# A change to a kernel

A Trainium2 kernel in raw Bass. Each change is traced through the code before it is run; then its result is given, and at the end why.

## The inputs

From the reference program:

~~~python
D_MODEL = 2048
BATCH = 1
SEQ = 256
DEPTH = 1
DEC_BATCH = 8
DEC_SEQ = 4
PAST_LEN = 2048
PAGE_SIZE = 128
HG_HEADS = 16
HG_DK = 128
HG_DV = 128
HG_CHUNK = 32
GDN_QK_HEADS = 16
GDN_V_HEADS = 32
GDN_DK = 128
GDN_DV = 128
GDN_CHUNK = 64
CONV_W = 4
D_FF = 4 * D_MODEL
NORM_EPS = 1e-6
HG_W = HG_HEADS * HG_DK
HG_VW = HG_HEADS * HG_DV
GDN_QK_W = GDN_QK_HEADS * GDN_DK
GDN_V_W = GDN_V_HEADS * GDN_DV
CONV_CH = 2 * GDN_QK_W + GDN_V_W
GDN_SCALE = GDN_DK ** -0.5
IN_SPLITS = (HG_W, HG_W, HG_VW, HG_VW, GDN_QK_W, GDN_QK_W, GDN_V_W, GDN_V_W, GDN_V_HEADS, GDN_V_HEADS, D_MODEL, D_MODEL)
N_IN = 4 * HG_W + 2 * GDN_QK_W + 2 * GDN_V_W + 2 * GDN_V_HEADS + 2 * D_MODEL
kernel_name = "hybrid_hgrn2_gdn_decoder_step"
_drawn_inputs = setup_inputs
def setup_inputs(seed: int = 0) -> dict:
    key = jax.random.key(seed)
    ks = jax.random.split(key, 24)
    f32 = jnp.float32
    def nrm(k, shape, scale):
        return jax.random.normal(k, shape, f32) * scale
    dt = jnp.exp(jax.random.uniform(ks[14], (DEPTH, GDN_V_HEADS), f32, math.log(1e-3), math.log(1e-1)))
    return {
        "x_prompt": nrm(ks[0], (BATCH, SEQ, D_MODEL), 1.0),
        "x_sample": nrm(ks[1], (DEC_BATCH, DEC_SEQ, D_MODEL), 1.0),
        "state_hgrn": nrm(ks[2], (DEPTH, DEC_BATCH, HG_HEADS, HG_DK, HG_DV), 0.5),
        "state_gdn": nrm(ks[3], (DEPTH, DEC_BATCH, GDN_V_HEADS, GDN_DK, GDN_DV), 0.1),
        "cache_conv": nrm(ks[4], (DEPTH, DEC_BATCH, CONV_W - 1, CONV_CH), 1.0),
        "c_prompt": nrm(ks[5], (BATCH, D_MODEL), 1.0),
        "c_sample": nrm(ks[6], (DEC_BATCH, D_MODEL), 1.0),
        "lb_logits": nrm(ks[7], (DEPTH + 1, HG_W), 0.1),
        "w_ada": nrm(ks[8], (DEPTH, D_MODEL, 6 * D_MODEL), 0.5 * D_MODEL ** -0.5),
        "b_ada": nrm(ks[9], (DEPTH, 6 * D_MODEL), 0.02),
        "norm_g": 1.0 + nrm(ks[10], (DEPTH, 4, D_MODEL), 0.02),
        "w_in": nrm(ks[11], (DEPTH, D_MODEL, N_IN), D_MODEL ** -0.5),
        "conv_w": nrm(ks[12], (DEPTH, CONV_W, CONV_CH), CONV_W ** -0.5),
        "A_log": jnp.log(jax.random.uniform(ks[13], (DEPTH, GDN_V_HEADS), f32, 1.0, 16.0)),
        "dt_bias": dt + jnp.log(-jnp.expm1(-dt)),
        "hg_norm_g": 1.0 + nrm(ks[15], (DEPTH, HG_DV), 0.02),
        "gdn_norm_g": 1.0 + nrm(ks[16], (DEPTH, GDN_DV), 0.02),
        "w_out_hg": nrm(ks[17], (DEPTH, HG_VW, D_MODEL), HG_VW ** -0.5),
        "w_out_gdn": nrm(ks[18], (DEPTH, GDN_V_W, D_MODEL), GDN_V_W ** -0.5),
        "w_o": nrm(ks[19], (DEPTH, D_MODEL, D_MODEL), D_MODEL ** -0.5),
        "w_up": nrm(ks[20], (DEPTH, D_MODEL, D_FF), D_MODEL ** -0.5),
        "w_down": nrm(ks[21], (DEPTH, D_FF, D_MODEL), D_FF ** -0.5),
    }
def setup_inputs(seed=0):
    import zlib
    import numpy as np
    out = dict(_drawn_inputs(seed))
    spreads = {}
    factors = {}
    for name, (base, spread) in spreads.items():
        noise = np.random.default_rng([zlib.crc32(name.encode()), seed]).standard_normal(out[name].shape)
        drawn = base * np.exp(spread * noise) if base else spread * noise
        out[name] = jnp.asarray(drawn.astype(out[name].dtype))
    for name, factor in factors.items():
        out[name] = (out[name] * factor).astype(out[name].dtype)
    return out
~~~

## The kernel

This version passes the check below. Parts that the changes do not touch are left out, as marked.

~~~python
from contextlib import ExitStack
import concourse.bass as bass
from concourse import mybir
F32 = mybir.dt.float32
F32R = mybir.dt.float32r
ALU = mybir.AluOpType
ACT = mybir.ActivationFunctionType
TABLE_SET = "natural_log_exp_and_others"
P = 128
RAW = 8
SPLIT = 4
PK = 4
# ... lines 13 to 40 left out
EARLIER = 16
# ... lines 42 to 46 left out
class At:
    def __init__(self, slab, n=0, slabs=0, before=0, mixed=False):
        self.slab0, self.n, self.slabs, self.mixed = slab, n, slabs, mixed
        self.piece0 = 4 * slab + before
        self.pieces = MIXED_PIECES if mixed else 4 * slabs
    def piece(self, k, q):
# ... lines 53 to 62 left out
    def slot(self, k, ring):
        return (self.piece0 + k) % ring
# ... lines 65 to 68 left out
    def drained(self, slab):
        return (self.slab0 + slab) // 2 + self.n * (self.slabs // 2)
def hybrid_layer(nc, x_prompt, x_sample, state_hgrn, state_gdn, cache_conv, c_prompt, c_sample, lb_logits,
# ... lines 72 to 74 left out
    TP, D = x_prompt.shape[1:]
    NB, TS = x_sample.shape[:2]
    NS = NB * TS
    T = TP + NS
    KT = D // P
    HH = state_hgrn.shape[2]
    GH = state_gdn.shape[2]
    GJ = GH // 2
    HC, GC = 32, 64
# ... lines 84 to 88 left out
    NC = 1 + NB
# ... lines 90 to 104 left out
    S_BG = 0
# ... lines 106 to 109 left out
    S_WA = S_GA1 + KT - 4
    S_G0 = S_WA + KT
    S_G1 = S_G0 + 6
    HALF = GJ // 2
    S_WB1 = S_G1 + 6 * HALF
# ... lines 115 to 118 left out
    S_WO = S_WB2 + KT
# ... lines 120 to 122 left out
    ADA_BLOCKS = 2 * D // AW
    MIXED = (S_WA, S_WB1, S_WB2, S_WO)
    MIXED_BLOCKS = KT // MIXED_SLABS
    def pos(slab, n=0, slabs=0, mixed=False):
        before = sum(16 * MIXED_BLOCKS for stage in MIXED if stage + KT <= slab)
        return At(slab, n, slabs, before, mixed)
    ADA_PARTS = 8 * ADA_BLOCKS
    ADA_LOADS = 16 * ADA_PARTS // (RAW // 2)
    with ExitStack() as ctx:
        def scoped(stack):
            def sb(name, shape, dt=F32):
                return stack.enter_context(nc.sbuf_tensor(name, shape, dt))
            return sb
        sb = scoped(ctx)
        sg = {n: ctx.enter_context(nc.semaphore(n)) for n in SIGNALS}
        sg.update({later: sg[earlier] for later, earlier in COUNTS_ON.items()})
        assert EARLIER == HH == KT
        raw_in = [ctx.enter_context(nc.semaphore(f"raw_in{i}")) for i in range(RAW // 2)]
# ... lines 141 to 145 left out
        ahi = sb("ahi", [P, KT, T], F32R)
        alo = sb("alo", [P, KT, T], F32R)
        ohi = sb("ohi", [P, KT, T], F32R)
        olo = sb("olo", [P, KT, T], F32R)
# ... lines 150 to 164 left out
        tab = sb("tab", [P, GH, 31])
        with ExitStack() as front:
# ... lines 167 to 177 left out
            with ExitStack() as part:
                sb = scoped(part)
                xtok = sb("xtok", [P, 2, D])
                xs = sb("xs", [P, D])
# ... lines 182 to 190 left out
                atmp = sb("atmp", [P, 2, T])
            with ExitStack() as part:
# ... lines 193 to 199 left out
                htok = sb("h_tok", [P, 4, P])
# ... lines 201 to 208 left out
        UW = 3 + TP + NB * (3 + TS)
        CW = UW - 3
        with ExitStack() as part:
            sb = scoped(part)
            gU = sb("g_U", [P, 4, UW])
            gca = sb("g_ca", [P, UW])
            gce = sb("g_ce", [P, UW])
            gC = sb("g_C", [P, 4, T])
            gz = sb("g_z", [P, 2, T])
            gcc = sb("g_cc", [P, 4, P])
            gtail = sb("g_tail", [P, 4, 27])
            gtq = sb("g_tq", [P, 3, P])
            gtk = sb("g_tk", [P, 3, P])
            gbv = sb("g_bv", [P, 3, 2, P])
            gbek = sb("g_bek", [P, 3, 2, P])
            gkl = sb("g_kl", [P, 2, 2, 2, P])
            gkls = sb("g_kls", [P, 2, P])
            gqp = sb("g_qp", [P, 3, 2, P])
# ... lines 227 to 232 left out
            gA = sb("g_A", [P, 4, P])
# ... lines 234 to 239 left out
            gats = sb("g_ats", [P, 2, NS])
# ... lines 241 to 243 left out
            gUs = sb("g_Us", [P, 2, NS])
# ... lines 245 to 249 left out
            gvns = sb("g_vns", [P, 2, P])
            with ExitStack() as rows_out:
                gto = scoped(rows_out)("g_to", [27, 4, P])
            gvX = sb("g_vX", [P, NB, P])
# ... lines 254 to 260 left out
            gss = sb("g_ss", [P, 3, 3, 2])
        with ExitStack() as part:
# ... lines 263 to 271 left out
            with ExitStack() as merged:
                sb = scoped(merged)
                mhi = sb("mhi", [P, KT, T], F32R)
                mlo = sb("mlo", [P, KT, T], F32R)
# ... lines 276 to 278 left out
        block = ctx.enter_context(nc.Block())
        def halves(ap):
            return ap[:, 0:TP], ap[:, TP:T].rearrange("p (b t) -> p b t", t=TS)
        def loop(eng, body, slab, slabs, count, apart=0):
            for n in range(apart):
                body(pos(slab, n, slabs), n)
            with eng.Fori(apart, count) as n:
                body(pos(slab, n, slabs), n)
        def mixed_loop(eng, body, slab, apart=0):
            for n in range(apart):
# ... lines 289 to 295 stand in the diff
        def repeat(eng, body, count):
            body(0)
            with eng.Fori(1, count) as n:
# ... lines 299 to 302 left out
        @block.sync
        def _(sp):
            def ada(c, l):
                column = (c // 2 + (c % 2) * (KT // 4)) * AW
                if 8 * c + l >= 4:
                    sp.wait_ge(sg["ada_used"], 8 * c + l - 3)
# ... lines 309 to 324 left out
            sp.dma_start(xs[0:NS, :], x_sample.rearrange("b t d -> (b t) d")).then_inc(sg["x_in"], 16)
            for c in range(ADA_BLOCKS):
                for l in range(4 if c == 0 else 0, 8):
                    ada(c, l)
# ... lines 329 to 335 stand in the diff
                for h in range(2):
                    piece = at.piece(k, 2 * h)
                    pair_free(at, piece)
                    s = at.slot(piece, RAW)
                    k0 = row + 8 * h
                    sp.dma_start(raw[:, s:s + 2].rearrange("p a k c -> p (a k) c"),
                                 weights[:, bass.ds(k0, 8) if not isinstance(k0, int) else slice(k0, k0 + 8),
                                         bass.ds(col, P)]).then_inc(raw_in[s // 2], 16)
                    for i in at.ada_after(k, h)[::2]:
                        piece = at.ada_piece(k, h, i)
                        pair_free(at, piece)
                        s = at.slot(piece, RAW)
                        sp.dma_start(raw[:, s:s + 2].rearrange("p a k c -> p a (k c)"),
                                     wada[:, i:i + 2, bass.ds(block * AW, AW)]).then_inc(raw_in[s // 2], 16)
# ... lines 350 to 361 left out
            def mixed(weights, row):
                def body(at, n):
                    for k in range(MIXED_SLABS):
                        slab(at, k, weights, row, k * P + n * (MIXED_SLABS * P), mixed_block(at.slab0, n))
                return body
# ... lines 367 to 405 left out
            sp.wait_ge(sg["h_stored"], 32 * HH)
# ... lines 407 to 413 left out
        def _(pe):
# ... lines 415 to 431 left out
            def x_turn(group):
                pe.wait_ge(sg["x_scaled"], 1)
                pe.wait_ge(sg["vec_made"], 1)
                for j in range(4 * group, 4 * group + 4):
                    if group > 0:
                        pe.wait_ge(sg["a_tmp"], j - 3)
# ... lines 438 to 440 left out
                    turn(bank[:, TP:TP + P], xs[:, j * P:(j + 1) * P], ident[:, :]).then_inc(sg["x_turned"], 1)
            pe.wait_ge(sg["cs_made"], 1)
            for c in range(ADA_BLOCKS):
                if c > 1:
                    pe.wait_ge(sg["ada_rows"], c - 1)
                for l in range(8):
# ... lines 447 to 450 left out
                    last.then_inc(sg["ada_used"], 1)
# ... lines 452 to 457 left out
            def products(at, k, hi, lo, between=None, ready=None, block=None):
                bank = acc[at.bank(k)]
                pe.wait_ge(sg[f"acc_free{at.bank(k)}"], at.drained(k))
# ... lines 461 to 467 stand in the diff
                            between(8 * k + 2 * q + r // 2)
                        if block is not None and (k, q, r) == (MIXED_SLABS - 1, 3, 1):
                            pe.wait_ge(sg["ada_rows"], block + 1)
                        if block is not None and (k, q, r) == (MIXED_SLABS - 1, 3, 2):
                            mod_turn(at.slab0)
                        kt = PK * q + r
                        mm(bank[:, 0:T], whi[:, s, r, :], hi[:, kt, :], start=(kt == 0), stop=False, skip_group_check=True)
                        mm(bank[:, 0:T], whi[:, s, r, :], lo[:, kt, :], start=False, stop=False, skip_group_check=True)
                        last = mm(bank[:, 0:T], wlo[:, s, r, :], hi[:, kt, :], start=False, stop=(kt == KT - 1), skip_group_check=True)
                    last.then_inc(sg["piece_used"], 1)
                    if q % 2 == 1:
                        for i in at.ada_after(k, q // 2):
                            mod_product(at, at.ada_piece(k, q // 2, i), i)
            def mod_product(at, piece, kt):
                pe.wait_ge(sg["lo_made"], at.pieces_before(piece) + 1)
                s = at.slot(piece, SPLIT)
                mm(R[4][0:2 * NC, :], cs2[:, kt, :], whi[:, s].rearrange("p k c -> p (k c)"), start=(kt == 0), stop=False)
                mm(R[4][0:2 * NC, :], cs2[:, kt, :], wlo[:, s].rearrange("p k c -> p (k c)"), start=False,
                   stop=(kt == KT - 1)).then_inc(sg["piece_used"], 1)
            def mod_turn(slab):
# ... lines 488 to 497 stand in the diff
                    pe.wait_ge(sg["bg_made"], 1)
                    for a in range(3):
                        rows_ = P if a < 2 else NS
                        last = turn(R[4][0:rows_, 64 * a:64 * a + 64], bg[:, 0, a * P:a * P + rows_], ident[0:64, 0:64])
# ... lines 502 to 512 left out
            def hgrn_steps(s, n):
# ... lines 514 to 536 left out
                if s == 15:
# ... lines 538 to 541 left out
                    for a in range(2):
                        mm(R[7][:, a * P:(a + 1) * P], htok[:, 2 + a, :], hAT[:, a * P:(a + 1) * P], start=(a == 0), stop=False,
# ... lines 544 to 549 left out
                        last = mm(R[7][:, TP + b * TS:TP + (b + 1) * TS], hS0[:, b, :], hX[:, 2, TP + b * TS:TP + (b + 1) * TS],
                                  start=False, stop=(b == NB - 1), skip_group_check=True)
                    last.then_inc(sg["h_o"], 1)
# ... lines 553 to 559 stand in the diff
            pe.wait_ge(sg["cs_made"], 2)
            def hgrn_body(at, n):
                for k in range(4):
                    products(at, k, ahi, alo, lambda s: hgrn_steps(s, n))
            loop(pe, hgrn_body, S_H1, 4, HH - 1, apart=1)
            for k in range(4):
                products(pos(S_GA0), k, ahi, alo, lambda s: hgrn_steps(s, HH - 1))
            def plain(hi, lo):
# ... lines 568 to 572 left out
            pe.wait_ge(sg["h_ohi"], HH)
            pe.wait_ge(sg["h_olo"], HH)
# ... lines 575 to 597 left out
            def delta_second(s, n, halos):
# ... lines 599 to 723 left out
                if s in WS:
# ... lines 725 to 728 left out
                    rows_ = slice(0, GC if c == 2 else P)
# ... lines 730 to 752 left out
            pe.wait_ge(sg["h_rs"], HH)
            pe.wait_ge(sg["h_t1"], HH)
            pe.wait_ge(sg["h_new"], 8 * HH)
            pe.wait_ge(sg["h_step"], 8 * HH)
            pe.wait_ge(sg["g_zero"], 1)
            for k in range(6):
                products(pos(S_G0), k, ahi, alo, lambda s: delta_first(s, 0))
            def delta_body(first):
                def body(at, n):
                    def between(s):
                        delta_first(s, n + first + 1) if s < 40 else None
                        delta_second(s, n + first, n + first + 2)
                        delta_first(s, n + first + 1) if s >= 40 else None
                    for k in range(6):
# ... lines 767 to 775 stand in the diff
                products(pos(S_GB0), k, ahi, alo, lambda s: delta_second(s, GJ - 1, GJ))
            loop(pe, plain(ahi, alo), S_GB1, 2, (KT - 6) // 2)
# ... lines 778 to 785 stand in the diff
            sum_channels(1)
            pe.wait_ge(sg["w_xin"], 32)
            for j in range(KT):
# ... lines 789 to 791 left out
                turn(R[3 + j % 2][:, TP:T], xin[0:NS, 2, j * P:(j + 1) * P], ident[0:NS, 0:NS]).then_inc(sg["w_xturned"], 1)
            sum_channels(2)
            with pe.Fori(0, FG) as g:
# ... lines 795 to 806 stand in the diff
                    pe.wait_ge(sg["w_h"], KT + 2 * n + k + 1)
                    pe.wait_ge(sg["y_out"], 2 * n)
                    for a in range(2):
# ... lines 810 to 815 left out
        @block.scalar
        def _(act):
# ... lines 818 to 824 left out
            def ada_out(c):
                act.wait_ge(sg["ada_used"], 8 * c + 8)
                if c > 1:
                    act.wait_ge(sg["ada_turned"], c - 1)
                f(modrow[:, c % 2, :], acc[c % 2][0:NC, :], ACT.Copy).then_inc(sg["ada_rows"], 1)
            def a_out(group):
                for j in range(4 * group, 4 * group + 4):
                    act.wait_ge(sg["a_tmp"], j + 1)
                    f(ahi[:, j, :], atmp[:, j % 2, :], ACT.Copy).then_inc(sg["a_hi"], 1)
# ... lines 834 to 839 left out
            f(xjunk[0:NS, :], xs[0:NS, :], ACT.Square, accum_out=xss[0:NS, 0, 2:3]).then_inc(sg["pro_act"], 1)
# ... lines 841 to 845 left out
            f(cs2[:, :, 0:NC], cst[:, :, :], ACT.Copy).then_inc(sg["c_exp"], 1)
# ... lines 847 to 851 left out
            def split_hi(at, k):
                k += AHEAD
                s, r = at.slot(k, SPLIT), at.slot(k, RAW)
                act.wait_ge(raw_in[r // 2], ADA_LOADS + at.loads_done(k))
                act.wait_ge(sg["piece_used"], atleast0(at.pieces_before(k) - SPLIT + 1))
                f(whi[:, s], raw[:, r], ACT.Copy).then_inc(sg["hi_made"], 1)
            def slab_done(at, k):
                act.wait_ge(sg["piece_used"], at.slab_end(k))
            def mod_out(at, k, q):
                if at.mixed and (k, q) == (MIXED_SLABS - 1, 2):
                    act.wait_ge(sg["piece_used"], at.pieces_before(at.piece(k, q)))
                    f(mod_rows[at.slab0][:, 0:AW], R[4][0:2 * NC, :], ACT.Copy).then_inc(sg["ada_rows"], 1)
            def slab_hi(at, k):
                for q in range(4):
                    split_hi(at, at.piece(k, q))
                    mod_out(at, k, q)
                    if q % 2 == 1:
                        for i in at.ada_after(k, q // 2):
# ... lines 870 to 877 stand in the diff
                    f(bg[0:GH, 1, :], acc[0][0:GH, 0:T], ACT.Exp, scale=-1.0).then_inc(sg["beta_exp"], 1)
                if s == 3:
# ... lines 880 to 897 left out
            def hgrn_own(at, s, i):
                if s == 8:
                    slab_done(at, 0)
                    act.wait_ge(sg[f"acc_free{at.bank(1)}"], at.drained(1))
                    f(he[:, :], acc[at.bank(0)][:, 0:T], ACT.Exp, scale=-1.0).then_inc(sg["h_qexp"], 1)
                    sigmoid(he[:, :], he[:, :], (sg["h_qexp"], i + 1), (sg["h_qden"], i + 1), sg["h_qrec"])
                if s == 16:
                    slab_done(at, 1)
                    act.wait_ge(sg[f"acc_free{at.bank(0)}"], at.drained(0) + 1)
                    f(he[:, :], acc[at.bank(1)][:, 0:T], ACT.Exp,
                      scale=-1.0).then_inc(sg[f"acc_free{at.bank(1)}"], 1)
                    sigmoid(he[:, :], he[:, :], (sg[f"acc_free{at.bank(1)}"], at.drained(1) + 1), (sg["h_fden"], i + 1),
# ... lines 910 to 931 left out
            def hgrn_prev(s, n):
# ... lines 933 to 947 left out
                if s == 23:
                    act.wait_ge(sg["h_out"], n + 1)
                    f(ohi[:, n, :] if isinstance(n, int) else ohi[:, bass.ds(n, 1), :].squeeze(1), hof[:, :], ACT.Copy).then_inc(sg["h_ohi"], 1)
# ... lines 951 to 961 left out
            def gate(at, k, g, pairs):
# ... lines 963 to 967 left out
                sigmoid(pa[:, k % 2, :], pb[:, k % 2, :], (sg[f"acc_free{at.bank(k)}"], at.drained(k) + 1),
# ... lines 969 to 986 left out
            def delta_own(at, s, j):
# ... lines 988 to 1010 left out
                if s == 43:
                    act.wait_ge(sg["g_turned"], j + 1)
                    for a in range(3):
                        m = P if a < 2 else NS
                        for k in range(2):
                            last = f(gqT[0:m, 0:P], (R[2], R[3], R[5])[a][0:m, k * P:(k + 1) * P], ACT.Square,
                                     accum_out=gss[0:m, 0, a, k:k + 1]).then_inc(sg["g_ss"], 1)
                            act.wait_ge(sg["g_ss"], EARLIER + 6 * j + 2 * a + k + 1)
                    f(gss[:, 1], gss[:, 0], ACT.Ln, bias=eps[:, :]).then_inc(sg["g_ssln"], 1)
                    act.wait_ge(sg["g_ssln"], EARLIER + j + 1)
                    f(gss[:, 2], gss[:, 1], ACT.Exp, scale=-0.5).then_inc(sg["g_rs"], 1)
# ... lines 1022 to 1044 left out
            def delta_prev(s, n, slot):
# ... lines 1046 to 1078 left out
                if s == 17:
                    act.wait_ge(sg["g_vtt"], n + 1)
                    f(gvns[0:NS, :, :], R[5][0:NS, 0:2 * P].rearrange("p (e v) -> p e v", v=P), ACT.Copy).then_inc(sg["g_vns"], 1)
# ... lines 1082 to 1098 left out
                if s == 44:
                    act.wait_ge(sg["g_oss"], n + 1)
                    act.wait_ge(sg["g_olo"], n)
# ... lines 1102 to 1105 left out
                if s == 47:
                    act.wait_ge(sg["g_out"], EARLIER + n + 1)
                    f(ohi[:, bass.ds(2 * slot, 2), :] if not isinstance(slot, int) else ohi[:, 2 * slot:2 * slot + 2, :],
                      gn2[:, :, :], ACT.Copy).then_inc(sg["g_ohi"], 1)
# ... lines 1110 to 1116 left out
            act.wait_ge(sg["g_zero"], 1)
# ... lines 1118 to 1136 left out
            def both(at, n):
                for k in range(MIXED_SLABS):
                    slab_hi(at, k)
                    act.wait_ge(sg["t_s3"], MIXED_SLABS * n + k + 1)
                    f(block_of(mhi, 2 * n, k), tt[:, k % 2, :], ACT.Copy).then_inc(sg["m_hi"], 1)
            mixed_loop(act, both, S_WB2)
            def mixed(at, n):
                for k in range(MIXED_SLABS):
                    slab_hi(at, k)
                    slab_done(at, k)
                    act.wait_ge(sg["w_sum"], atleast0(MIXED_SLABS * n + k - 1))
                    f(block_of(mix, 2 * n, k), acc[at.bank(k)][:, 0:T], ACT.Copy)
                    f(tt[:, k % 2, :], acc[at.bank(k)][:, 0:T], ACT.Square).then_inc(sg[f"acc_free{at.bank(k)}"], 1)
# ... lines 1150 to 1164 left out
            with act.Fori(0, KT // 2) as n:
                for k in range(2):
                    act.wait_ge(sg["b_tmp"], EARLIER + 2 * n + k + 1)
                    f(block_of(ahi, n, k), tin[:, k, 1, :], ACT.Copy).then_inc(sg["b_hi"], 1)
            def up(g):
                with act.Fori(0, KT // 2) as n:
                    at = pos(S_FF, n + g * KT, 2)
                    for k in range(2):
# ... lines 1173 to 1177 left out
                        f(block_of(ohi, n, k), tu[:, k, :], ACT.Copy).then_inc(sg["f_hi"], 1)
# ... lines 1179 to 1184 left out
            with act.Fori(0, KT // 2) as n:
                at = pos(S_FF, n + FG * KT - KT // 2, 2)
                for k in range(2):
                    slab_hi(at, k)
                    act.wait_ge(sg[f"acc_free{at.bank(k)}"], at.drained(k) + 1)
# ... lines 1190 to 1199 left out
        @block.vector
        def _(dve):
            ts, tt_, stt, rec = nc.vector.tensor_scalar, nc.vector.tensor_tensor, nc.vector.scalar_tensor_tensor, nc.vector.reciprocal
            copy = nc.vector.tensor_copy
            MUL, ADD, SUB = ALU.mult, ALU.add, ALU.subtract
            steps = [0]
            def step(ins):
                steps[0] += 1
                ins.then_inc(sg["pro_dve"], 1)
# ... lines 1209 to 1223 stand in the diff
            l0, l1 = vec[:, 0, 4 * KT:5 * KT], vec[:, 0, 5 * KT:6 * KT]
            step(tt_(lbx[:, 4, :], l0, l1, ALU.max))
            step(tt_(lbx[:, 0, :], l0, lbx[:, 4, :], SUB))
            tt_(lbx[:, 1, :], l1, lbx[:, 4, :], SUB).then_inc(sg["lb_diff"], 1)
# ... lines 1228 to 1235 left out
            ts(xs[0:NS, :], xs[0:NS, :], xss[0:NS, 2, 2:3], None, MUL).then_inc(sg["x_scaled"], 1)
            dve.wait_ge(sg["c_exp"], 2)
            tt_(cs2[:, :, NC:2 * NC], cst[:, :, :], cs2[:, :, 0:NC].bitcast(F32), SUB).then_inc(sg["cs_made"], 1)
            def ada_add(c):
                j = 4 * (c // 2) + (c % 2) * KT
                dve.wait_ge(sg["ada_turned"], c + 1)
                tt_(mod1[:, j:j + 4, :], R[6 + c % 2][:, 0:4 * NC].rearrange("p (q v) -> p q v", v=NC),
                    vec[:, 1, j:j + 4].unsqueeze(2).to_broadcast([P, 4, NC]), ADD).then_inc(sg["ada_free"], 1)
# ... lines 1244 to 1251 left out
            def mods(j):
                return lambda part: mod1[:, j, 0:1] if part == 0 else mod1[:, j, 1:NC].unsqueeze(2).to_broadcast([P, NB, TS])
            def a_tiles(group):
                j0 = 4 * group
                m = mod1[:, KT + j0:KT + j0 + 4, :]
                step(ts(m, m, 1.0, None, ADD))
# ... lines 1258 to 1268 stand in the diff
                a_tiles(group)
            ada_add(ADA_BLOCKS - 2)
            def split_lo(at, k):
                k += AHEAD
                s, r = at.slot(k, SPLIT), at.slot(k, RAW)
                dve.wait_ge(sg["hi_made"], at.pieces_before(k) + 1)
                dve.wait_ge(sg["piece_used"], atleast0(at.pieces_before(k) - SPLIT + 1))
                tt_(wlo[:, s], raw[:, r], whi[:, s].bitcast(F32), SUB).then_inc(sg["lo_made"], 1)
# ... lines 1277 to 1282 left out
            def mod_add(at, n):
# ... lines 1284 to 1288 left out
                tt_(m, both_[:, :, 0, :], bias.unsqueeze(2).to_broadcast([P, 4, NC]), ADD).then_inc(sg["ada_free"], 1)
                dve.wait_ge(sg["ada_free"], 2 * b - ADA_BLOCKS + 1)
                tt_(m, m, both_[:, :, 1, :], ADD).then_inc(sg["ada_free"], 1)
            def mod_scaled(stage, j, g, plus_one):
                done = mixed_block(stage, MIXED_BLOCKS)
# ... lines 1294 to 1297 left out
                step(tt_(m, m, vec[:, 0, g * KT:(g + 1) * KT].unsqueeze(2).to_broadcast([P, KT, NC]), MUL))
            def drained(at, k):
                dve.wait_ge(sg[f"acc_free{at.bank(k)}"], at.drained(k) + 1)
            for k in range(AHEAD):
                split_lo(pos(S_BG), k - AHEAD)
# ... lines 1303 to 1308 stand in the diff
                last = nc.vector.memset(htoks[rows_, :, :], 0.0)
            last.then_inc(sg["tab_made"], 1)
            lo_, hi2 = slice(0, GH), slice(GH, 2 * GH)
            def bg_steps(s):
# ... lines 1313 to 1351 left out
                if s == 31:
                    copy(tab[:, :, 15:27], bgs[:, 192:576].rearrange("p (c h) -> p h c", h=GH)).then_inc(sg["tab_made"], 1)
# ... lines 1354 to 1362 left out
            def hgrn_own(at, s, i):
                if s == 9:
                    dve.wait_ge(sg["h_decayed_p"], i)
                    silu(at, 0, i, "q", hq[:, :])
                    copy(hsc[:, :], lbt[:, i, :] if isinstance(i, int) else lbt[:, bass.ds(i, 1), :].squeeze(1)).then_inc(sg["h_sc"], 1)
                if s == 17:
                    drained(at, 1)
# ... lines 1370 to 1392 left out
            def hgrn_prev(at, s, n):
# ... lines 1394 to 1399 left out
                if s == 10:
                    dve.wait_ge(sg["h_ds"], n + 1)
                    dve.wait_ge(sg["h_o"], n)
                    dve.wait_ge(sg["h_stored"], 32 * n)
# ... lines 1404 to 1416 left out
                if s == 21:
# ... lines 1418 to 1421 left out
                    dve.wait_ge(sg[f"acc_free{at.bank(1)}"], at.drained(1))
                    tt_(hof[:, :], ht1[:, :], hsg[:, :], MUL).then_inc(sg["h_out"], 1)
                if s == 24:
# ... lines 1425 to 1427 left out
                    tt_(o_, hof[:, :], h_.bitcast(F32), SUB).then_inc(sg["h_olo"], 1)
# ... lines 1429 to 1438 left out
            loop(dve, lambda at, n: hgrn(at, n + 1, n), S_H1, 4, HH - 1, apart=1)
            for s in range(33):
                if s % 2 == 0 and s < 32:
                    split_lo(pos(S_GA0), s // 2)
                hgrn_prev(pos(S_GA0), s, HH - 1)
            def only_lo(at, n):
# ... lines 1445 to 1453 stand in the diff
                    dve.wait_ge(sg[f"t_in{k % 2}"], 16 * m + 16)
# ... lines 1455 to 1480 stand in the diff
                if s == 5:
                    dve.wait_ge(sg["g_halo_turned"], j + 1)
                    copy(sample_of(gU[:, :, :], 0)[:, :, :, 0:3], R[7][:, :].rearrange("p (c r) -> p c r", c=4)[:, :, 0:24].rearrange("p c (b s) -> p c b s", s=3)
                         ).then_inc(sg["g_halo"], 1)
                if s in (10, 18, 26, 34):
                    k = (s - 10) // 8
                    drained(at, k)
# ... lines 1488 to 1492 left out
                    ts(gca[:, 0:CW], gU[:, k, 0:CW], gcw[:, k, 0:1], None, MUL).then_inc(sg["g_part"], 1)
# ... lines 1494 to 1510 left out
                if s == 41:
# ... lines 1512 to 1514 left out
                    copy(gsc[:, :, :], head(tab, 2 * j, 2)).then_inc(sg["g_sc"], 1)
# ... lines 1516 to 1529 left out
                if s in (42, 48):
# ... lines 1531 to 1536 left out
                    drained(at, 4 + k)
# ... lines 1538 to 1543 left out
            def delta_prev(s, n, slot):
# ... lines 1545 to 1559 left out
                if s == 7:
                    dve.wait_ge(sg["g_l1"], EARLIER + n + 1)
                    tt_(gUi[:, :, :], ident[:, :].unsqueeze(1).to_broadcast([P, 4, P]), R[2][:, :].rearrange("p (q s) -> p q s", s=P), SUB)
                    tt_(gUs[0:NS, :, :], ident[0:NS, 0:NS].unsqueeze(1).to_broadcast([NS, 2, NS]),
                        R[4][0:NS, 0:2 * NS].rearrange("p (e s) -> p e s", s=NS), SUB).then_inc(sg["g_u1"], 1)
# ... lines 1565 to 1569 left out
                if s in UT:
# ... lines 1571 to 1577 left out
                    tt_(gUi[:, :, :], gUi[:, :, :], R[2][:, :].rearrange("p (q s) -> p q s", s=P), SUB).then_inc(sg["g_unew"], 1)
# ... lines 1579 to 1609 left out
                if s == 46:
                    dve.wait_ge(sg["g_ors"], n + 1)
                    dve.wait_ge(sg["g_ohi"], n)
# ... lines 1613 to 1617 left out
                if s == 47:
                    dve.wait_ge(sg["g_ohi"], n + 1)
                    tt_(head(olo, 2 * slot, 2), gn2[:, :, :], head(ohi, 2 * slot, 2).bitcast(F32), SUB).then_inc(sg["g_olo"], 1)
# ... lines 1621 to 1627 left out
            dve.wait_ge(sg["g_zero"], 1)
# ... lines 1629 to 1644 left out
            def both(at, n):
                for k in range(MIXED_SLABS):
# ... lines 1647 to 1653 left out
                    drained(at, k)
# ... lines 1655 to 1658 left out
                    tt_(block_of(mlo, 2 * n, k), tt[:, e, :], block_of(mhi, 2 * n, k).bitcast(F32), SUB).then_inc(sg["m_lo"], 1)
# ... lines 1660 to 1670 left out
            def mixed(at, n):
                for k in range(MIXED_SLABS):
                    slab_lo(at, k)
                    if k == MIXED_SLABS - 1:
                        mod_add(at, n)
                    drained(at, k)
                    add_square(MIXED_SLABS * n + k, k % 2)
# ... lines 1678 to 1705 left out
            def add_pair(before, n):
                for k in range(2):
                    dve.wait_ge(sg["w_hsq"], before - KT + 2 * n + k + 1)
# ... lines 1709 to 1714 left out
            def feed_lo(n):
                for k in range(2):
                    dve.wait_ge(sg["b_hi"], 2 * n + k + 1)
                    tt_(block_of(alo, n, k), tin[:, k, 1, :], block_of(ahi, n, k).bitcast(F32), SUB).then_inc(sg["b_lo"], 1)
            def feed_input(n):
# ... lines 1720 to 1722 left out
                if not (isinstance(n, int) and n == 0):
                    feed_lo(n - 1)
                    dve.wait_ge(sg["b_lo"], 2 * n)
# ... lines 1726 to 1739 left out
            def up(g):
                with dve.Fori(0, KT // 2) as n:
                    at = pos(S_FF, n + g * KT, 2)
                    for k in range(2):
                        slab_lo(at, k)
                        drained(at, k)
                        m = g * KT + 2 * n
                        dve.wait_ge(sg["f_lo"], EARLIER + m)
# ... lines 1748 to 1750 left out
                        tt_(block_of(olo, n, k), tu[:, k, :], block_of(ohi, n, k).bitcast(F32), SUB).then_inc(sg["f_lo"], 1)
            def down(at, n, k):
                slab_lo(at, k)
                dve.wait_ge(sg["piece_used"], at.slab_end(k))
                dve.wait_ge(sg[f"acc_free{at.bank(k)}"], at.drained(k))
# ... lines 1756 to 1789 left out
        def _(pool):
            pt, ps = nc.gpsimd.tensor_tensor, nc.gpsimd.tensor_scalar
            MUL, SUB = ALU.mult, ALU.subtract
# ... lines 1793 to 1848 left out
            def decayed(i):
# ... lines 1850 to 1852 left out
                pt(hX[:, 2, :], hq[:, :], hE[:, 2, :], MUL)
                pt(hX[:, 3, :], hk[:, :], hE[:, 3, :], MUL).then_inc(sg["h_decayed_p"], 1)
            def store(n):
                pool.wait_ge(sg["h_new"], 8 * (n + 1))
                out = hg_prompt[0, 0].rearrange("h d v -> d h v")
# ... lines 1858 to 1863 stand in the diff
            def hgrn(n):
                spread(n)
# ... lines 1866 to 1868 left out
            repeat(pool, hgrn, HH - 1)
            spread(HH - 1)
            store(HH - 1)
# ... lines 1872 to 1883 left out
            def load_gate(j, k):
                pool.dma_start(pa[:, k, :], scratch(gate_d, j)).then_inc(sg[f"t_in{k}"], 16)
            for k in range(2):
                pool.wait_ge(sg[f"acc_free{pos(S_WA).bank(k)}"], pos(S_WA).drained(k))
                load_gate(k, k)
            with pool.Fori(1, KT // 2) as n:
                at = pos(S_WA, n, 2)
                for k in range(2):
                    pool.wait_ge(sg[f"acc_free{at.bank(k)}"], at.drained(k))
                    save(merged_d, 2 * n - 2 + k, k)
                    load_gate(2 * n + k, k)
            for k in range(2):
                at = pos(S_WA + KT - 2)
                pool.wait_ge(sg[f"acc_free{at.bank(k)}"], at.drained(k) + 1)
# ... lines 1898 to 1921 left out
            def own(j):
# ... lines 1923 to 1945 left out
                scaled(gkls[0:NS], NS, 2, 8).then_inc(sg["g_tokd"], 1)
# ... lines 1947 to 1959 left out
            def prev(n, between=None, cache=False):
# ... lines 1961 to 1965 left out
                pt(gTs[:, :, :], ident[0:NS, 0:NS].unsqueeze(1).to_broadcast([NS, 2, NS]), glevs[:, 0], SUB).then_inc(sg["g_t1"], 1)
# ... lines 1967 to 1971 left out
                pt(gats[0:NS, :, :], gGRs[:, 1], gQKms[:, :].unsqueeze(1).to_broadcast([NS, 2, NS]), MUL).then_inc(sg["g_attn"], 1)
# ... lines 1973 to 1981 left out
                for e in range(2):
                    pt(gS0[:, e], gS0[:, e], gsc[:, e, 19:27].unsqueeze(2).to_broadcast([P, NB, P]), MUL).then_inc(sg["g_sdec"], 1)
# ... lines 1984 to 1999 left out
            pool.wait_ge(sg["g_zero"], 1)
# ... lines 2001 to 2013 left out
            with pool.Fori(0, KT // 2) as n:
                at = pos(S_WB1, n, 2)
                for k in range(2):
                    pool.wait_ge(sg[f"acc_free{at.bank(k)}"], at.drained(k) + 1)
# ... lines 2018 to 2036 left out
            pool.wait_ge(sg["g_olo"], GJ)
# ... lines 2038 to 2068 left out
~~~

## The check

Each version is built for the chip and then run in the instruction-level simulator with its race detector on. The run must end, and the outputs must be finite and agree with the reference within bounds. A version can fail by a data race, a semaphore race, a deadlock, NaN or inf, wrong values, a read of memory that it has not written, or a refusal by the build. The simulator fills memory that was never written with NaN and refuses most reads of bytes that still belong to an earlier tile.

## Change 1, to the kernel above

~~~diff
--- before.py
+++ after.py
@@ -289,7 +289,7 @@
                 body(pos(slab, n, MIXED_SLABS, True), n)
             with eng.Fori(apart, MIXED_BLOCKS) as n:
                 body(pos(slab, n, MIXED_SLABS, True), n)
-        mod_rows = {S_WA: htok[0:2 * NC].rearrange("p a c -> p (a c)"), S_WB1: gA[0:2 * NC].rearrange("p a c -> p (a c)"),
+        mod_rows = {S_WA: gC[0:2 * NC].rearrange("p a c -> p (a c)"), S_WB1: gA[0:2 * NC].rearrange("p a c -> p (a c)"),
                     S_WB2: ytok[0:2 * NC].rearrange("p k a c -> p (k a c)"), S_WO: ytok[0:2 * NC].rearrange("p k a c -> p (k a c)")}
         def mixed_block(slab, n):
             return ADA_BLOCKS + MIXED.index(slab) * MIXED_BLOCKS + n
@@ -329,7 +329,7 @@
             def pair_free(at, piece):
                 free = at.pieces_before(piece) - 6
                 if isinstance(free, int) and free <= 0:
-                    sp.wait_ge(sg["ada_used"], ADA_PARTS)
+                    sp.wait_ge(sg["ada_used"], ADA_PARTS - RAW // 2 + at.slot(piece, RAW) // 2 + 1)
                 else:
                     sp.wait_ge(sg["lo_made"], free)
             def slab(at, k, weights, row, col, block=None):
@@ -461,7 +461,8 @@
                 for q in range(4):
                     pe.wait_ge(sg["lo_made"], at.pieces_before(at.piece(k, q)) + 1)
                     if ready:
-                        pe.wait_ge(sg[ready], PK * q + PK)
+                        made, before, tiles = ready
+                        pe.wait_ge(sg[made], before + (PK * q + PK) // tiles)
                     s = at.slot(at.piece(k, q), SPLIT)
                     for r in range(PK):
                         if between and r % 2 == 0:
@@ -488,10 +489,10 @@
                 for q in range(4):
                     last = turn(R[7][:, 2 * q * NC:2 * (q + 1) * NC], mod_rows[slab][:, q * P:(q + 1) * P], ident[0:2 * NC, 0:2 * NC])
                 last.then_inc(sg["ada_turned"], 1)
-            def mixed(hi, lo):
+            def mixed(hi, lo, ready=None):
                 def body(at, n):
                     for k in range(MIXED_SLABS):
-                        products(at, k, hi, lo, block=mixed_block(at.slab0, n))
+                        products(at, k, hi, lo, ready=ready, block=mixed_block(at.slab0, n))
                 return body
             def bg_steps(s):
                 if s == 10:
@@ -553,7 +554,7 @@
                 if s == 19:
                     pe.wait_ge(sg["h_sq"], n + 1)
                     mm(R[4][:, 0:T], ones[:, :], hsq[:, :], start=True, stop=True).then_inc(sg["h_ss"], 1)
-            products(pos(S_BG), 0, ahi, alo, ready="a_lo")
+            products(pos(S_BG), 0, ahi, alo, ready=("a_lo", 0, 1))
             for k in range(4):
                 products(pos(S_H0), k, ahi, alo, bg_steps)
             pe.wait_ge(sg["chunk_exp"], 1)
@@ -767,9 +768,7 @@
                         products(at, k, ahi, alo, between)
                 return body
             loop(pe, delta_body(0), S_G1, 6, HALF, apart=1)
-            pe.wait_ge(sg["g_ohi"], HALF)
-            pe.wait_ge(sg["g_olo"], HALF)
-            mixed_loop(pe, mixed(ohi, olo), S_WB1)
+            mixed_loop(pe, mixed(ohi, olo, ready=("g_olo", 0, 2)), S_WB1)
             pe.wait_ge(sg["ada_free"], ADA_BLOCKS + 4 * MIXED_BLOCKS)
             loop(pe, delta_body(HALF), S_G2, 6, GJ - 1 - HALF)
             for k in range(6):
@@ -778,8 +777,7 @@
             pe.wait_ge(sg["g_ohi"], GJ)
             pe.wait_ge(sg["g_olo"], GJ)
             mixed_loop(pe, mixed(ohi, olo), S_WB2)
-            pe.wait_ge(sg["m_lo"], KT)
-            mixed_loop(pe, mixed(mhi, mlo), S_WO)
+            mixed_loop(pe, mixed(mhi, mlo, ready=("m_lo", 0, 1)), S_WO)
             def sum_channels(v):
                 pe.wait_ge(sg["w_sum"], v * KT)
                 mm(R[2][:, 0:T], ones[:, :], tsum[:, :], start=True, stop=True).then_inc(sg["w_ss"], 1)
@@ -795,12 +793,11 @@
                 with pe.Fori(0, KT // 2) as n:
                     at = pos(S_FF, n + g * KT, 2)
                     for k in range(2):
-                        products(at, k, ahi, alo, ready="b_lo")
+                        products(at, k, ahi, alo, ready=("b_lo", 0, 1))
                 with pe.Fori(0, KT // 2) as n:
                     at = pos(S_FF, n + g * KT + KT // 2, 2)
-                    pe.wait_ge(sg["f_lo"], EARLIER + g * KT + KT)
                     for k in range(2):
-                        products(at, k, ohi, olo)
+                        products(at, k, ohi, olo, ready=("f_lo", EARLIER + g * KT, 1))
             sum_channels(3)
             def result_turn(n):
                 for k in range(2):
@@ -870,8 +867,10 @@
                             split_hi(at, at.ada_piece(k, q // 2, i))
             for k in range(AHEAD):
                 split_hi(pos(S_BG), k - AHEAD)
+            split_hi(pos(S_BG), 0)
             a_out(ADA_BLOCKS // 2 - 1)
-            slab_hi(pos(S_BG), 0)
+            for k in range(1, 4):
+                split_hi(pos(S_BG), k)
             def bg_steps(s):
                 if s == 1:
                     slab_done(pos(S_BG), 0)
@@ -1209,15 +1208,15 @@
                 dve.wait_ge(sg["pro_dve"], steps[0])
             nc.vector.memset(rows[:, :, :], 0.0)
             nc.vector.memset(xss[:, :, :], 1.0).then_inc(sg["rows_zeroed"], 1)
-            nc.vector.memset(tab[:, :, :], 0.0)
-            for rows_ in (slice(NS, 2 * NS), slice(2 * NS, P)):
-                nc.vector.memset(xs[rows_, :], 0.0)
             dve.wait_ge(sg["c_exp"], 1)
             step(ts(ce[:, 1, :], ce[:, 0, :], 1.0, None, ADD))
             step(rec(ce[:, 2, :], ce[:, 1, :]))
             tt_(cst[:, :, 0], R[3][:, 0:KT], ce[:, 2, 0:KT], MUL)
             tt_(cst[:, :, 1:NC], R[3][:, P:2 * P].rearrange("p (b k) -> p k b", k=KT),
                 ce[:, 2, 16:16 + P].rearrange("p (b k) -> p k b", k=KT), MUL).then_inc(sg["cs_made"], 1)
+            nc.vector.memset(tab[:, :, :], 0.0)
+            for rows_ in (slice(NS, 2 * NS), slice(2 * NS, P)):
+                nc.vector.memset(xs[rows_, :], 0.0)
             dve.wait_ge(sg["vec_turned"], 1)
             copy(vec[:, :, :], R[2][:, :].rearrange("p (q c) -> p q c", c=P)).then_inc(sg["vec_made"], 1)
             dve.wait_ge(sg["vec_made"], 1)
@@ -1258,11 +1257,9 @@
                 step(tt_(m, m, vec[:, 0, j0:j0 + 4].unsqueeze(2).to_broadcast([P, 4, NC]), MUL))
                 for j in range(j0, j0 + 4):
                     dve.wait_ge(sg["x_turned"], j + 1)
-                    dve.wait_ge(sg["a_hi"], max(j - 1, 0))
+                    dve.wait_ge(sg["a_lo"], max(j - 1, 0))
                     steps[0] += 1
                     modulate(atmp[:, j % 2, :], R[2 + j % 4][:, 0:T], mods(KT + j), mods(j), ("pro_dve", steps[0]), "a_tmp")
-                    dve.wait_ge(sg["a_hi"], j + 1)
-                    tt_(alo[:, j, :], atmp[:, j % 2, :], ahi[:, j, :].bitcast(F32), SUB).then_inc(sg["a_lo"], 1)
             for group in range(ADA_BLOCKS // 2 - 1):
                 ada_add(2 * group)
                 ada_add(2 * group + 1)
@@ -1303,6 +1300,7 @@
             ada_add(ADA_BLOCKS - 1)
             a_tiles(ADA_BLOCKS // 2 - 1)
             slab_lo(pos(S_BG), 0)
+            dve.wait_ge(sg["a_lo"], KT)
             for rows_ in (slice(NS, 2 * NS), slice(2 * NS, P)):
                 nc.vector.memset(hiXs[rows_, :, :], 0.0)
                 nc.vector.memset(hAT[rows_, TP:T], 0.0)
@@ -1445,9 +1443,32 @@
                 for k in range(2):
                     slab_lo(at, k)
             loop(dve, only_lo, S_GA1, 2, (KT - 4) // 2)
+            def delta_clears(k):
+                if k == 0:
+                    dve.wait_ge(sg["h_olo"], HH)
+                    dve.wait_ge(sg["h_stored"], 32 * HH)
+                    nc.vector.memset(gU[:, :, 0:3], 0.0)
+                    for rows_ in (slice(NS, 2 * NS), slice(2 * NS, P)):
+                        nc.vector.memset(gvX[rows_, :, :], 0.0)
+                for rows_ in (slice(NS, 2 * NS), slice(2 * NS, P)) if k == 1 else ():
+                    nc.vector.memset(gkls[rows_, :, :], 0.0)
+                    nc.vector.memset(gvns[rows_, :, :], 0.0)
+                    nc.vector.memset(gats[rows_, :, :], 0.0)
+                    nc.vector.memset(gUs[rows_, :, :], 0.0)
+                    for t in (gtq, gtk):
+                        nc.vector.memset(t[rows_, 2, :], 0.0)
+                for rows_ in (slice(NS, 2 * NS), slice(2 * NS, P)) if k == 2 else ():
+                    for t in (gqp, gbek, gbv):
+                        nc.vector.memset(t[rows_, 2, :, :], 0.0)
+                if k == 3:
+                    nc.vector.memset(gcc[:, :, :], 0.0)
+                    nc.vector.memset(gkl[:, :, :, :, :], 0.0)
+                    nc.vector.memset(gss[:, :, :, :], 1.0).then_inc(sg["g_zero"], 1)
             def gated(at, n):
                 for k in range(MIXED_SLABS):
                     slab_lo(at, k)
+                    if isinstance(n, int):
+                        delta_clears(k)
                     if k == MIXED_SLABS - 1:
                         mod_add(at, n)
                     m = 2 * n + k // 2
@@ -1455,26 +1476,8 @@
                     dve.wait_ge(sg[f"t_stored{k % 2}"], 16 * (M_WA // 2 + m))
                     dve.wait_ge(sg["piece_used"], at.slab_end(k))
                     tt_(pb[:, k % 2, :], acc[at.bank(k)][:, 0:T], pa[:, k % 2, :], MUL).then_inc(sg[f"acc_free{at.bank(k)}"], 1)
-            mixed_loop(dve, gated, S_WA)
+            mixed_loop(dve, gated, S_WA, apart=1)
             mod_scaled(S_WA, 2, 1, False)
-            drained(pos(S_WA, KT // 2 - 1, 2), 0)
-            drained(pos(S_WA, KT // 2 - 1, 2), 1)
-            dve.wait_ge(sg["h_olo"], HH)
-            dve.wait_ge(sg["h_stored"], 32 * HH)
-            nc.vector.memset(gU[:, :, 0:3], 0.0)
-            for rows_ in (slice(NS, 2 * NS), slice(2 * NS, P)):
-                nc.vector.memset(gvX[rows_, :, :], 0.0)
-                nc.vector.memset(gkls[rows_, :, :], 0.0)
-                nc.vector.memset(gvns[rows_, :, :], 0.0)
-                nc.vector.memset(gats[rows_, :, :], 0.0)
-                nc.vector.memset(gUs[rows_, :, :], 0.0)
-                for t in (gtq, gtk):
-                    nc.vector.memset(t[rows_, 2, :], 0.0)
-                for t in (gqp, gbek, gbv):
-                    nc.vector.memset(t[rows_, 2, :, :], 0.0)
-            nc.vector.memset(gcc[:, :, :], 0.0)
-            nc.vector.memset(gkl[:, :, :, :, :], 0.0)
-            nc.vector.memset(gss[:, :, :, :], 1.0).then_inc(sg["g_zero"], 1)
             def head(t, i, size=1):
                 return t[:, i:i + size] if isinstance(i, int) else t[:, bass.ds(i, size)]
             def delta_own(at, s, j):
@@ -1858,6 +1861,10 @@
                 out = out[:, n, :] if isinstance(n, int) else out[:, bass.ds(n, 1), :].squeeze(1)
                 pool.dma_start(out, hS[:, NHC - 1, :]).then_inc(sg["h_stored"], 16)
                 pool.dma_start(head_of(hg_sample, n), hSn[:, :, :]).then_inc(sg["h_stored"], 16)
+            for j in range(KT):
+                pool.wait_ge(sg["a_hi"], j + 1)
+                pool.wait_ge(sg["a_tmp"], j + 1)
+                pt(alo[:, j, :], atmp[:, j % 2, :], ahi[:, j, :].bitcast(F32), SUB).then_inc(sg["a_lo"], 1)
             pool.wait_ge(sg["tab_made"], 1)
             load_state(0)
             decayed(0)
~~~

### Trace

1. Hunks in order.
- H1: `mod_rows[S_WA]` moves from `htok` to `gC` ([P,4,T], 1152 columns flat).
- H2: `pair_free` waits on `ada_used` per raw pair instead of for all 64.
- H3/H4/H5: `ready` becomes (semaphore, before, tiles); `mixed` forwards it; `a_lo` call adapted.
- H6: PE waits on `g_ohi`/`g_olo` ≥ HALF replaced by `("g_olo",0,2)`.
- H7: `m_lo` ≥ KT replaced by `("m_lo",0,1)`.
- H8: `b_lo` adapted; `f_lo` wait moved into `products`.
- H9: ACT runs `split_hi(pos(S_BG), 0)` before the last `a_out`.
- H10: memsets of `tab` and `xs` pad rows move behind `cs_made`.
- H11: DVE `a_tiles` loses the `alo` subtraction and waits on `a_lo`.
- H12: DVE gains `a_lo` ≥ KT.
- H13/H14: delta clears move into the first S_WA block; two `drained` waits removed; `apart=1`.
- H15: Pool computes `alo`.

2. Constants: KT=16, T=288, NS=32, NC=9, GJ=16, HALF=8, RAW=8. `mod_turn` uses four 128-column blocks, so AW=512, ADA_BLOCKS=8, ADA_PARTS=64, ADA_LOADS=256. `block_of(.., 2 * n, k)` with `m = 2 * n + k // 2` fits MIXED_SLABS=4, MIXED_BLOCKS=4.

3. H2. ADA_LOADS = 16·64/4 is the offset on each `raw_in`, so each of the four pairs takes 16 ada loads. `ada` waits `ada_used` ≥ 8c+l−3, which frees part m−4: a ring of four. The last parts 60..63 then lie in pairs 0..3. The new thresholds are 64−4+pair+1: slot 0→61, 2→62, 4→63, 6→64. Pair 0 needs part 60 consumed, which is count 61; pair 3 needs part 63, count 64. Does a new increment of `raw_in[0]` overtake an earlier wait? The PE wait for part 60 precedes its `ada_used` increment, so it does not. The mapping of part to pair (lines 309–324, 447–450) is left out; the printed ring arithmetic agrees with the thresholds.

4. H3, H5, H8 with tiles=1, before=0 give 4, 8, 12, 16, the old values. For `f_lo`: g=0 gives 20, 24, 28, 32; q reads kt=4q..4q+3. DVE increments `f_lo` once per tile in order after EARLIER (`f_lo` ≥ EARLIER+m in `up`), so 16+16g+4q+4 covers tiles up to 4q+3. `olo` is computed from `ohi`, so it carries ACT's write. The old final value EARLIER+g·KT+KT is reached at q=3, before any `piece_used` of that slab's end.

5. H6. Thresholds (4q+4)//2 = 2, 4, 6, 8; each `g_olo` covers `head(olo, 2 * slot, 2)`, so count 2 covers tiles 0..3 and 8 covers all 16. `g_olo` n+1 follows `wait_ge(g_ohi, n + 1)`, so the dropped `g_ohi` wait is implied. What else did `g_olo` ≥ 8 guard? PE now runs q=0..2 of slab 0 into `acc`, behind `acc_free`, plus `mod_product` after q=1 into `R[4][0:18]` with `start=(kt == 0)`. Can R[4] still be read by pair 7's `delta_prev`? The printed DVE read is at s=7. PE's `lo_made` wait for S_WB1 piece 0 is met by a `split_lo` issued AHEAD pieces early, inside the last delta body and well after s=7 for a small AHEAD. The late steps printed (46, 47) touch `gn2`, `ohi`, `olo`. The bank used around `g_oss` at s=44 (lines 1082–1105, 1579–1617) is left out. This exposure stays open only on unseen lines.

6. H7. Thresholds 4..16 against `m_lo`, one per tile, read from `mhi`, so ACT's write is carried. `mod_product` into R[4] in S_WO block 0: the previous reader is ACT's `mod_out`, which PE awaited through `ada_rows` ≥ block+1 at (3,3,1) of the last S_WB2 block. Ordered.

7. H11, H15, per tile j: DVE waits `x_turned` j+1, `a_lo` j−1, writes `atmp[j%2]`, raises `a_tmp`; ACT raises `a_hi`; Pool waits both and raises `a_lo`. For j=2, DVE needs `a_lo` ≥ 1: Pool read slot 0 for j=0, and did so after `a_hi` ≥ 1, so ACT's read is covered too. For j=15 it needs 14, i.e. tile 13, the same slot. Operands: `atmp`, `ahi`, `alo` are SBUF, so Pool's lack of a PSUM port does not apply. The output is F32R from a GpSimd `tensor_tensor`; the Trainium skill does not say whether this output is refused. That is a build risk left open. Consecutive Pool instructions write different `alo` columns and read none of each other's. Pool code before the loop (lines 1793–1848) is left out; the following `tab_made` ≥ 1 comes from DVE after its a_tiles, so there is no cycle there.

8. H9. Cycle check: ACT `split_hi(0)` handles piece AHEAD, waits `raw_in` and `piece_used` ≥ max(0, AHEAD−3). With PE stopped on `a_lo`, this must be 0, needing AHEAD ≤ 3; SPLIT=4 requires that already, since the old `split_lo` prologue and ring of four allow no more. `raw_in` needs SP's `pair_free`, needing at most `ada_used` 64, which PE produces without the last `a_out`. Piece AHEAD+1 waits `piece_used` ≥ AHEAD−2, possibly 1; it comes after `a_out`, and PE's piece 0 needs `a_lo` ≥ 4 only. S_BG is not mixed, so `range(1, 4)` equals the rest of `slab_hi`. DVE's last `a_tiles` j=14, 15 need `a_lo` 13, 14, which need ACT's `a_out(3)`, reached after `split_hi(0)` with no dependence on DVE's later code. Closed.

9. H12. The `hiXs`, `hAT`, `htoks` memsets fall in a sibling scope of `atmp`. `a_lo` ≥ 16 orders them after all Pool and ACT reads of `atmp`; `tab_made` passes that on.

10. H10. PE reads all 128 rows of `xs` in `x_turn`, after `x_scaled` and `vec_made`, both raised by DVE instructions later than the moved memsets. The memsets never carried an increment; the covering increments remain. The DMA writes rows 0:32, the memsets rows 32:128, so they are disjoint.

11. H13, H14, H1. The g tensors alias the `front` scope. Which front tensors are live during S_WA? `htok` was, as `mod_rows`; H1 moves it. `pa`, `pb` are used in `gated`; ACT's `gate` and later stages use them, and their allocation lines are left out. The clears wait `h_olo` ≥ 16 and `h_stored` ≥ 512 as before. The removed `drained` pair ordered the end of S_WA; `ohi`/`olo` are top-level. `mod_rows` now uses `gC[0:18, 0:512]`: ACT writes it in `mod_out`, PE reads the same columns after `ada_rows`, so it is written under that name first. `gC` is not cleared, so there is no clash with the memsets. Its first write follows ACT's `piece_used` wait in slab 3, after PE's `h_ohi`/`h_olo` waits. Against the state-store DMAs: PE's later pieces need `lo_made` from `slab_lo` at k=1, issued after DVE's `h_stored` wait at k=0, so the order holds.

12. `g_zero` now rises in block 0 instead of after S_WA. PE, ACT and DVE reach their `g_zero` waits only after their own S_WA loops; Pool's lies after its drained waits at lines 1895–1897. The later `gC` writer in delta follows S_G0 products, which PE issues after the last `mod_turn`. `apart=1` gives n=0 as int, then Fori(1,4); semaphore counts are unchanged.

13. Weighing: no printed line yields a certain fault. The riskiest new accesses are the early clears over `front` bytes, closed by `h_olo`/`h_stored`, and the early R[4] write in S_WB1, closed only partly by `lo_made`. The F32R Pool output is a possible refusal. The forecast is a pass, with a race as the next most likely outcome.

Verdict before the run: it passes the check (chance of passing: 57 in 100).

### Result

The version passed the check. It also gave the right result on a Trainium2 chip.

## Why change 1 passed

A near version failed with a data race:

~~~text
RaceCondition: Serialization hazard (Pool instruction with Q7 core 2 writing SBUF partitions 32-47 then Pool instruction with Q7 core 0 writing SBUF partitions 32-47): the earlier instruction is Pool instruction #221 and engine Pool is only synchronized with Pool instructions through #200 when the current instruction issues; two Q7 cores both reading, or both writing, the same 16 SBUF partitions at the same time can corrupt data and hang the Pool engine (seen on trn2 hardware). Make the Pool engine wait for the earlier instruction's completion before it issues the current one.
Earlier instruction:
[cut]
~~~

From that version to this one:

~~~diff
--- before.py
+++ after.py
@@ -1444,7 +1444,30 @@
                     slab_lo(at, k)
             loop(dve, only_lo, S_GA1, 2, (KT - 4) // 2)
+            def delta_clears(k):
+                if k == 0:
+                    dve.wait_ge(sg["h_olo"], HH)
+                    dve.wait_ge(sg["h_stored"], 32 * HH)
+                    nc.vector.memset(gU[:, :, 0:3], 0.0)
+                    for rows_ in (slice(NS, 2 * NS), slice(2 * NS, P)):
+                        nc.vector.memset(gvX[rows_, :, :], 0.0)
+                for rows_ in (slice(NS, 2 * NS), slice(2 * NS, P)) if k == 1 else ():
+                    nc.vector.memset(gkls[rows_, :, :], 0.0)
+                    nc.vector.memset(gvns[rows_, :, :], 0.0)
+                    nc.vector.memset(gats[rows_, :, :], 0.0)
+                    nc.vector.memset(gUs[rows_, :, :], 0.0)
+                    for t in (gtq, gtk):
+                        nc.vector.memset(t[rows_, 2, :], 0.0)
+                for rows_ in (slice(NS, 2 * NS), slice(2 * NS, P)) if k == 2 else ():
+                    for t in (gqp, gbek, gbv):
+                        nc.vector.memset(t[rows_, 2, :, :], 0.0)
+                if k == 3:
+                    nc.vector.memset(gcc[:, :, :], 0.0)
+                    nc.vector.memset(gkl[:, :, :, :, :], 0.0)
+                    nc.vector.memset(gss[:, :, :, :], 1.0).then_inc(sg["g_zero"], 1)
             def gated(at, n):
                 for k in range(MIXED_SLABS):
                     slab_lo(at, k)
+                    if isinstance(n, int):
+                        delta_clears(k)
                     if k == MIXED_SLABS - 1:
                         mod_add(at, n)
@@ -1454,5 +1477,5 @@
                     dve.wait_ge(sg["piece_used"], at.slab_end(k))
                     tt_(pb[:, k % 2, :], acc[at.bank(k)][:, 0:T], pa[:, k % 2, :], MUL).then_inc(sg[f"acc_free{at.bank(k)}"], 1)
-            mixed_loop(dve, gated, S_WA)
+            mixed_loop(dve, gated, S_WA, apart=1)
             mod_scaled(S_WA, 2, 1, False)
             def head(t, i, size=1):
@@ -1871,20 +1894,4 @@
                 pool.wait_ge(sg[f"acc_free{pos(S_WA).bank(k)}"], pos(S_WA).drained(k))
                 load_gate(k, k)
-            pool.wait_ge(sg["h_olo"], HH)
-            pool.wait_ge(sg["h_stored"], 32 * HH)
-            nc.gpsimd.memset(gU[:, :, 0:3], 0.0)
-            for rows_ in (slice(NS, 2 * NS), slice(2 * NS, P)):
-                nc.gpsimd.memset(gvX[rows_, :, :], 0.0)
-                nc.gpsimd.memset(gkls[rows_, :, :], 0.0)
-                nc.gpsimd.memset(gvns[rows_, :, :], 0.0)
-                nc.gpsimd.memset(gats[rows_, :, :], 0.0)
-                nc.gpsimd.memset(gUs[rows_, :, :], 0.0)
-                for t in (gtq, gtk):
-                    nc.gpsimd.memset(t[rows_, 2, :], 0.0)
-                for t in (gqp, gbek, gbv):
-                    nc.gpsimd.memset(t[rows_, 2, :, :], 0.0)
-            nc.gpsimd.memset(gcc[:, :, :], 0.0)
-            nc.gpsimd.memset(gkl[:, :, :, :, :], 0.0)
-            nc.gpsimd.memset(gss[:, :, :, :], 1.0).then_inc(sg["g_zero"], 1)
             with pool.Fori(1, KT // 2) as n:
                 at = pos(S_WA, n, 2)
~~~

The early clears of the delta buffers were the most exposed place. Two things keep them right. They wait on `h_olo` ≥ 16 and `h_stored` ≥ 512, and `delta_clears` issues them as `nc.vector.memset`, run once through `apart=1`.

The near version had the same waits but used `nc.gpsimd.memset`, back to back. The deciding rule comes from the message: two Q7 cores must not write the same 16 partitions unless a completion wait or an explicit drain lies between them. The pair is likely `memset(gU[:, :, 0:3])` over all partitions (core 2 on 32–47) and then `memset(gvX[rows_, :, :])` with `slice(NS, 2 * NS)` = 32:64 (core 0 on 32–47). These are different tensors, so disjoint bytes give no protection.

The Trainium skill, "GPSIMD Engine Reference", agrees that consecutive Pool instructions are no barrier between cores. No run of the near version on a chip is shown.

The kernel before change 1 also had these clears on VectorE, where no Q7 cores take part. The one new Pool instruction, the `alo` subtraction, spans all 128 partitions in each operand, so each core keeps its partitions across the 16 trips.

The trace in hindsight. Step 11 decided it, without examining which engine issues the clears.

Step 8 is false at "needing AHEAD ≤ 3; SPLIT=4 requires that already". The old prologue's last piece waits `piece_used` ≥ AHEAD−4, which allows 4, and `piece_used` 1 needs only `a_lo` ≥ 4.

Step 7 cleared the Pool loop by "different `alo` columns"; under the message's rule the full-partition operands clear it.

Steps 3, 5, 7, 8, 9, 11 and 12 rested on left-out lines, and step 2 inferred AW and MIXED_SLABS.

The result settles that the build accepts the F32R Pool output. It also settles that the detector flags neither the early `R[4]` write nor the early clears.

To carry over. When memsets or other writes are placed on GpSimd, compare the start partitions of consecutive Pool instructions. A full-partition write followed by one starting at partition 32 needs a completion wait or an explicit drain between them, even on different tensors.
